# A change to a kernel

A Trainium2 kernel in raw Bass. Each change is traced through the code before it is run; then its result is given, and at the end why.

## The inputs

From the reference program:

~~~python
D_MODEL = 1024
BATCH = 1
SEQ = 256
DEPTH = 2
CTX_LEN = 256
GRID_W = 64
N_BRANCH = 3
BRANCH_W = D_MODEL // 2
RET_HEADS = 4
RET_DK = BRANCH_W // RET_HEADS
DIFF_HEADS = 4
DIFF_DV = BRANCH_W // DIFF_HEADS
DIFF_DQK = DIFF_DV // 2
MLP_GROUPS = 4
MLP_GW = BRANCH_W // MLP_GROUPS
CHUNK = 128
RET_CHUNK = 128
Q_BLOCK = 128
ROPE_BASE = 10000.0
EPS = 1e-6
KV_SIZES = (BRANCH_W, BRANCH_W, BRANCH_W, BRANCH_W)
REST_SIZES = (BRANCH_W,) * 7 + (N_BRANCH * D_MODEL,)
IN_SIZES = KV_SIZES + REST_SIZES
KV_COLS = 4 * BRANCH_W
IN_COLS = KV_COLS + 7 * BRANCH_W + N_BRANCH * D_MODEL
HEAD_DIM = 64
SB_HEADS = 8
FOX_HEADS = 8
DSA_HEADS = 8
DSA_KV_HEADS = 2
DSA_GROUP = DSA_HEADS // DSA_KV_HEADS
IDX_HEADS = 4
IDX_DIM = 64
BRANCH_WIDTH = SB_HEADS * HEAD_DIM
D_FF = 4 * D_MODEL
ROPE_THETA = 500000.0
ROT_DIM = HEAD_DIM // 4
TOPK_MAX = 256
NORM_EPS = 1e-6
COL_TOTAL = sum(COL_SIZES)
COL_SPLITS = tuple(sum(COL_SIZES[:i + 1]) for i in range(len(COL_SIZES) - 1))
def setup_inputs(seed=0):
    out = dict(first_inputs(seed))
    for name, value in second_inputs(seed + 1).items():
        if name != "x":
            out[name + "_2"] = value
    return out
def setup_inputs(seed=0):
    import zlib
    import numpy as np
    out = dict(_drawn_inputs(seed))
    spreads = {}
    factors = {'diff_lambda_k': 4.013, 'g_mix_2': 2.68, 'g_final_2': 2.712}
    for name, (base, spread) in spreads.items():
        noise = np.random.default_rng([zlib.crc32(name.encode()), seed]).standard_normal(out[name].shape)
        drawn = base * np.exp(spread * noise) if base else spread * noise
        out[name] = jnp.asarray(drawn.astype(out[name].dtype))
    for name, factor in factors.items():
        out[name] = (out[name] * factor).astype(out[name].dtype)
    return out
~~~

## The kernel

This version passes the check below. Parts that the changes do not touch are left out, as marked.

~~~python
import math
from contextlib import ExitStack, contextmanager
import numpy as np
import concourse.bass as bass
from concourse import mybir
F32, F32R, BF16, I32 = mybir.dt.float32, mybir.dt.float32r, mybir.dt.bfloat16, mybir.dt.int32
ACT, ALU, AX = mybir.ActivationFunctionType, mybir.AluOpType, mybir.AxisListType
P = 128
D = 1024
S = 256
TT = S // P
KT = D // P
CH = 512
SLAB_K = 2
MODZ, MODW, MODN = 8, 3, 256
SLOTS = 4
DEPTH = 2
# ... lines 18 to 21 left out
H1, DK1 = 4, 128
# ... lines 23 to 25 left out
ROT = DH // 8
# ... lines 27 to 37 left out
    def __call__(self, sem, n=1):
# ... lines 39 to 53 left out
def constants():
    p = np.arange(P)
    tok = np.arange(S, dtype=np.float32)
    rows, cols = (np.arange(S) // 64).astype(np.float32), (np.arange(S) % 64).astype(np.float32)
    def angles(dim):
        n = dim // 4
        inv = (np.float32(10000.0) ** (-np.arange(n, dtype=np.float32) / np.float32(n))).astype(np.float32)
        ang = np.concatenate([rows[:, None] * inv, cols[:, None] * inv], axis=-1)
        both = np.stack([np.cos(ang), np.sin(ang)], axis=1).astype(np.float32)
        return both.reshape(TT, P, 2, dim // 2).transpose(1, 0, 2, 3).reshape(P, -1)
# ... lines 64 to 68 left out
    pick = np.zeros((2, 2, 32, 4, 2, 2), np.float32)
# ... lines 70 to 73 left out
    parts = dict(
        ident=np.eye(P, dtype=np.float32), pick=pick.reshape(P, -1), rope_r=angles(DK1), rope_d=angles(DH), reach=reach,
# ... lines 76 to 89 left out
def packs(inp, parts, half):
# ... lines 91 to 94 left out
    cond = np.stack([by_part(inp["c"][0]), by_part(inp["c_ctx"])], axis=2).reshape(P, -1)
# ... lines 96 to 98 left out
    return dict(cond=cond, small=np.concatenate(small, axis=1), stage=np.concatenate(stage, axis=1),
                const=np.concatenate(list(parts.values()), axis=1), pos=by_part(inp["positions_2"][0]))
def build(nc, g, out):
    sizes = {k: v.shape[1] for k, v in constants()[0].items()}
    place = {"at": (nc.sbuf_base + 31) // 32 * 32}
    def sb_at(name, shape, dt, offset):
        return nc.alloc_sbuf_tensor_at(name, shape, dt, offset=offset)
    def sb(name, shape, dt=F32):
        size = int(np.prod(shape[1:])) * mybir.dt.size(dt)
        at = place["at"]
        place["at"] = at + (size + 31) // 32 * 32
        place[name] = at
        return sb_at(name, shape, dt, at)
    with ExitStack() as ctx:
        def sem(name):
            return ctx.enter_context(nc.semaphore(name))
# ... lines 115 to 123 left out
        modz = sb_at("modz", [P, MODZ, SLAB_K, CH], F32, zb)
# ... lines 125 to 167 left out
        fgw = sb_at("fgw", [P, TT, P // PART, PART], F32, cb + 10752)
        eb = place["at"]
        e = sb("e", [P, 2, 2, CH])
        aT = sb("aT", [P, 2, CH])
        tmp = sb_at("tmp", [P, 2, 2, 2, 3 * P], F32, eb)
# ... lines 173 to 179 stand in the diff
        starts = np.cumsum([0, *sizes.values()]).tolist()
        cst = {k: const[:, at:at + n] for (k, n), at in zip(sizes.items(), starts)}
        half = sb("half", [P, 3, P], BF16)
        ident, later, every, upto = cst["ident"], cst["later"], cst["every"], cst["upto"]
        ident16, causal16, strict16 = half[:, 0], half[:, 1], half[:, 2]
        rope_r = cst["rope_r"].rearrange("p (t c n) -> p t c n", t=TT, c=2)
        rope_d = cst["rope_d"].rearrange("p (t c n) -> p t c n", t=TT, c=2)
# ... lines 187 to 196 stand in the diff
        bmodT = small[:, sm_at[0]:sm_at[1]].rearrange("p (l k) -> p l k", l=DEPTH)
        gpreT = small[:, sm_at[1]:sm_at[2]].rearrange("p (l k) -> p l k", l=DEPTH)
        gpostT = small[:, sm_at[2]:sm_at[3]].rearrange("p (l k) -> p l k", l=DEPTH)
        bs = small[:, sm_at[3]:sm_at[4]].rearrange("p (l a) -> p l a", l=DEPTH)
# ... lines 201 to 211 left out
        lam = sb("lam", [P, 4])
        nlam = sb("nlam", [P, DEPTH])
# ... lines 214 to 224 left out
        ang = sb("ang", [P, 4, TT, ROT])
        rope_2 = sb("rope_2", [P, TT, 2, ROT])
# ... lines 227 to 233 left out
        a_banks = ctx.enter_context(nc.psum_tensor("A", [P, 4, CH], F32))
        G = [g_banks[:, i] for i in range(4)]
        A = [a_banks[:, i] for i in range(4)]
# ... lines 237 to 243 left out
        UP = [[G[0], G[1]], [A[0], A[1]]]
# ... lines 245 to 248 left out
        modz_full = [sem(f"modz_full{i}") for i in range(MODZ)]
# ... lines 250 to 255 stand in the diff
        eps_set = sem("eps_set")
        act_step, dve_step = sem("act_step"), sem("dve_step")
        silu_c = sem("silu_c")
        lg_exp, lg_ready, lam_dot, lam_exp = sem("lg_exp"), sem("lg_ready"), sem("lam_dot"), sem("lam_exp")
        ang_ready, sin_ready = sem("ang_ready"), sem("sin_ready")
        projected, evacuated, out_projected, out_evacuated = (sem(n) for n in (
            "projected", "evacuated", "out_projected", "out_evacuated"))
        mod_turned, modT_ready = sem("mod_turned"), sem("modT_ready")
# ... lines 264 to 273 left out
        state_v, state_sum, state_copied = sem("state_v"), sem("state_sum"), sem("state_copied")
# ... lines 275 to 302 left out
        FIRST = [(FL, CH), (FL + CH, NARROW), (FL + CH + NARROW, NARROW)]
# ... lines 304 to 309 stand in the diff
        LATE_SLABS = (len(LATE) + len(GATE_HOMES)) * SLOTS
# ... lines 311 to 314 left out
        def _(sp):
            w = Tally(sp)
            def slab(mat, row, col, slot, n=CH):
                sp.wait_ge(lo_ready, w(lo_ready))
                src = mat[bass.ds(row, SLAB_K * P), bass.ds(col, n)].rearrange("(k p) n -> p k n", p=P)
                sp.dma_start(raw[:, slot, :, 0:n], src).then_inc(raw_full[slot], 16)
# ... lines 321 to 326 left out
            mods = {"n": 0}
            def mod_slab():
                i = mods["n"]
                mods["n"] += 1
                l, r = divmod(i, 6 * SLOTS)
                c, q = divmod(r, SLOTS)
                src = flat["w_mod"][l * D + q * SLAB_K * P:l * D + (q + 1) * SLAB_K * P, c * CH:(c + 1) * CH]
                src = src.rearrange("(k p) n -> p k n", p=P)
                if i < 4 * SLOTS:
                    if i >= MODZ:
# ... lines 337 to 346 stand in the diff
                mod_slab()
            def merge(wb, wo, row_b, row_o):
                for u in range(6):
                    for s in range(2):
                        slab(wb, row_b + (u % 3) * W + s * SLAB_K * P, (u // 3) * CH, 2 * (u % 2) + s)
                for s0 in (0, 2):
                    for n in range(D // CH):
                        for s in range(2):
# ... lines 355 to 365 stand in the diff
                else:
                    with w.loop(4, {lo_ready.name: SLOTS}) as i:
                        chunk(flat["w_in"], l * D, i * CH)
                if full:
# ... lines 370 to 387 left out
            for t in range(TT):
                for c in range(D // CH):
                    cols = slice(c * CH, (c + 1) * CH)
                    sp.wait_ge(out_ready, w(out_ready))
                    sp.dma_start(out[0][t * P:(t + 1) * P, cols], x[:, t, cols]).then_inc(out_stored, 16)
            sp.wait_ge(out_stored, w(out_stored, 16 * TT * (D // CH)))
        @block.gpsimd
        def _(pool):
# ... lines 396 to 411 left out
        def _(act):
            w = Tally(act)
            def link(ins):
                ins.then_inc(act_step, 1)
                act.wait_ge(act_step, w(act_step))
            def split(slot, n=CH):
                act.wait_ge(raw_full[slot], w(raw_full[slot], 16))
                act.activation(whi[:, slot, :, 0:n], raw[:, slot, :, 0:n], ACT.Copy).then_inc(hi_ready, 1)
# ... lines 420 to 458 left out
            def turned_high(scale, shift, banks=HB, quarters=range(4), high=h_pairs[0]):
                for q in quarters:
                    act.wait_ge(h_turned, w(h_turned))
                    for k in range(2 * q, 2 * q + 2):
                        part = banks[q][:, (k % 2) * S:(k % 2 + 1) * S]
# ... lines 464 to 482 left out
            def square_sum(src, t, n):
                part = ss[:, 2 * n + t:2 * n + t + 1]
                act.activation(junk[:, n * CH:(n + 1) * CH], src, ACT.Square, accum_out=part).then_inc(squared, 1)
# ... lines 486 to 538 left out
            act.activation(cond[:, 8:].rearrange("p (k n) -> p k n", k=KT)[:, :, 0:2], cT[:], ACT.Silu).then_inc(silu_c, 1)
            def tables(l):
                at = 0
                for part in dist_parts[l]:
                    n = part.shape[1] * TT * S
                    act.dma_start(part[:].rearrange("p a n -> p (a n)"), g["k_dist"][:, at:at + n]).then_inc(tables_in, 16)
                    at += n
                act.dma_start(wsins[l][:], g["mlp_w_s"][l].rearrange("a i j -> i a j")).then_inc(tables_in, 16)
            def mod_copy(bank, dst, chunks=2):
                act.wait_ge(mod_used, w(mod_used, chunks * SLOTS))
                act.activation(dst[:], bank[:, 0:MODN], ACT.Copy).then_inc(mod_copied, 1)
# ... lines 550 to 552 left out
            for n, (is_x, l, full) in enumerate(PASSES):
                if n == 0:
# ... lines 555 to 559 left out
                    act.wait_ge(modT_ready, w(modT_ready))
# ... lines 561 to 568 left out
                def decays(heads, l):
                    for h in heads:
                        if h >= 2:
                            act.wait_ge(decay_built, w(decay_built))
                        act.activation(e[:, h % 2, 0], dists[l][0], ACT.Exp, scale=lg[:, l, 0, h:h + 1])
                        act.activation(e[:, h % 2, 1], dists[l][1], ACT.Exp, scale=lg[:, l, 1, h:h + 1]).then_inc(decay_exp, 1)
# ... lines 575 to 612 left out
                    pass_by(1)
# ... lines 614 to 620 stand in the diff
                    decays((0, 1), l)
# ... lines 622 to 625 left out
                def copy_states():
                    for b, bank in enumerate(STATE_BANKS[n]):
                        act.wait_ge(state_sum, w(state_sum))
                        act.activation(state[:, 2 * b:2 * b + 2].rearrange("p h d n -> p (h d n)"), bank[:], ACT.Copy,
                                       scale=DK1 ** -0.5).then_inc(state_copied, 1)
# ... lines 631 to 644 left out
                    pass_by(1)
# ... lines 646 to 664 stand in the diff
                    copy_states()
                if not full:
                    continue
                for i in range(2 * (H1 + 1)):
# ... lines 669 to 674 left out
                for i in range(m + 2):
                    if i >= 2:
# ... lines 677 to 679 left out
                        act.activation(rtmp[:, 2 + t, h * P:(h + 1) * P], G[i % 2][:, 0:P], ACT.Square,
                                       accum_out=ss[:, 8 + t * H1 + h:9 + t * H1 + h]).then_inc(diff_read, 1)
# ... lines 682 to 697 left out
                    if 1 <= i <= m:
                        j = i - 1
                        act.wait_ge(diff_turned, w(diff_turned))
                        act.activation(aT[:, j % 2, 0:nk], A[2 * (j % 2)][:, 0:nk], ACT.Copy).then_inc(diff_aT, 1)
# ... lines 702 to 730 left out
                def beside_merge(u):
# ... lines 732 to 734 left out
                        act.wait_ge(x_in, w(x_in, 16))
# ... lines 736 to 741 stand in the diff
                        decays((0, 1), 1)
# ... lines 743 to 747 left out
                def edge():
                    if n == 1:
                        act.wait_ge(modT_ready, w(modT_ready))
# ... lines 751 to 755 left out
            def layer(l):
# ... lines 757 to 773 left out
                for c, col in enumerate(SECOND):
                    evacuate((c + 1) % 2, [z2[:, t, col:col + CH] for t in range(TT)], ACT.Copy, scale,
                             beside=lambda s, c=c: copy_beside(c, s))
# ... lines 777 to 884 left out
        def _(dve):
            w = Tally(dve)
            def link(ins):
                ins.then_inc(dve_step, 1)
                dve.wait_ge(dve_step, w(dve_step))
            def norm(src):
                dve.wait_ge(rms_ready, w(rms_ready))
                link(dve.reciprocal(rstd[:, 0:TT], rms[:, 0:TT]))
                for t in range(TT):
                    dve.tensor_scalar(normed[:, t], src[:, t], rstd[:, t:t + 1], None, ALU.mult).then_inc(norm_ready, 1)
# ... lines 895 to 898 left out
            def turned_low(scale, shift, banks=HB, quarters=range(4), pairs=h_pairs):
                for q in quarters:
# ... lines 901 to 909 left out
                    else:
                        for k, part in parts:
                            ins = dve.scalar_tensor_tensor(low[:, k % 2], part, scale(k), high[:, k % 2].bitcast(F32),
                                                           ALU.mult, ALU.subtract)
                    ins.then_inc(h_split, 1)
# ... lines 915 to 927 stand in the diff
            def last_residual(src):
# ... lines 929 to 958 left out
            def split_low(dst_hi, dst_lo, banks=A):
                for n, (hi, lo) in enumerate(zip(dst_hi, dst_lo)):
                    dve.wait_ge(split_hi, w(split_hi))
                    dve.tensor_tensor(lo, banks[n % len(banks)][:], hi.bitcast(F32), ALU.subtract).then_inc(split_lo, 1)
# ... lines 963 to 972 left out
            def merge(gate, part, then_norm=None, direct=(), split=True, edge=None):
# ... lines 974 to 976 left out
                for u in range(6):
# ... lines 978 to 982 left out
                    for t in range(TT):
                        dve.wait_ge(branch_out, w(branch_out))
                        bank = G[2 * (u % 2) + t]
                        if b == 0:
                            dve.tensor_tensor(part(t, n), bank[:], gate(2 * b + n, t), ALU.mult).then_inc(merged, 1)
                        else:
                            link(dve.tensor_tensor(bank[:], bank[:], gate(2 * b + n, t), ALU.mult))
                            dve.tensor_tensor(part(t, n), part(t, n), bank[:], ALU.add).then_inc(merged, 1)
# ... lines 991 to 999 left out
            dve.memset(cond[:], 0.0).then_inc(eps_set, 1)
# ... lines 1001 to 1006 stand in the diff
                link(dve.reciprocal(den, den))
# ... lines 1008 to 1014 left out
                dve.tensor_tensor(lg[:].rearrange("p l d h -> p (l d h)"), t1, acc, ALU.subtract).then_inc(lg_ready, 1)
            def other_constants():
                dve.wait_ge(consts_in, w(consts_in, 16 * N_CONST))
                dve.wait_ge(stage_in, w(stage_in, 16 * N_STAGE))
                dve.tensor_copy(half[:].rearrange("p a n -> p (a n)"), stage[:, 0:3 * P])
                dve.tensor_copy(sumw[:, 0], later)
# ... lines 1021 to 1026 stand in the diff
                    ins = dve.tensor_scalar(ang[:, 1, t], cst["inv2"], ang[:, 0, t, 0:1], None, ALU.mult)
                link(ins)
                big = 1.5 * 2.0 ** 23
                link(dve.tensor_scalar(ang[:, 3], ang[:, 1], 1.0 / (2 * math.pi), big, ALU.mult, ALU.add))
                link(dve.tensor_scalar(ang[:, 3], ang[:, 3], big, None, ALU.subtract))
                turn = [6.28125, 0.00193500518798828125, 2 * math.pi - 6.28125 - 0.00193500518798828125]
                src = ang[:, 1]
                for c in turn:
                    link(dve.scalar_tensor_tensor(ang[:, 2], ang[:, 3], -c, src, ALU.mult, ALU.add))
                    src = ang[:, 2]
# ... lines 1037 to 1054 stand in the diff
                        dve.wait_ge(decay_exp, w(decay_exp))
                        dve.tensor_tensor(e[:, h % 2, 0], e[:, h % 2, 0], dists[l][2], ALU.mult)
                        link(dve.tensor_tensor(e[:, h % 2, 1], e[:, h % 2, 1], dists[l][3], ALU.mult))
# ... lines 1058 to 1064 stand in the diff
                    decays((1,), l)
                def state_values():
                    dve.wait_ge(reach_ready, w(reach_ready))
                    for h in range(H1):
# ... lines 1069 to 1075 left out
                def state_values_from_bank():
                    homes = z[:, :, RQ:RQ + 4 * W].rearrange("p b (a n) -> p b a n", a=2)
                    dve.wait_ge(reach_ready, w(reach_ready))
                    for t in range(TT):
                        values = G[2 + t][:].rearrange("p (b a n) -> p b a n", b=2, a=2)
                        for d in range(2):
                            at = (t * 2 + d) * DK1
                            reach = reachv[:, 2 * t, d].rearrange("p (b a) -> p b a", a=2).unsqueeze(3)
                            ins = dve.tensor_tensor(homes[:, :, :, at:at + DK1], values, reach.to_broadcast([P, 2, 2, DK1]), ALU.mult)
                    ins.then_inc(state_v, H1)
# ... lines 1086 to 1094 left out
                    continue
# ... lines 1096 to 1106 stand in the diff
                                                             (DQ, 2 * H1, rope_d))):
                        v = z[:, :, col:col + W].rearrange("p t (h c n) -> p t h c n", h=heads, c=2)
                        for t in range(TT):
# ... lines 1110 to 1117 left out
                            dve.tensor_tensor(v[:, t, :, 0], x1, s2, ALU.subtract)
                            dve.tensor_tensor(v[:, t, :, 1], x2, s1, ALU.add).then_inc(rope_done, 1)
# ... lines 1120 to 1130 stand in the diff
                    dve.wait_ge(evacuated, w(evacuated, 5 * TT))
# ... lines 1132 to 1134 left out
                for i in range(H1 + 1):
# ... lines 1136 to 1141 stand in the diff
                            dve.wait_ge(ret_cross, w(ret_cross))
# ... lines 1143 to 1147 left out
                            for t in range(TT):
                                part = e[:, h % 2, 1, t * P:(t + 1) * P]
# ... lines 1150 to 1156 left out
                        if is_x:
                            part = e[:, h % 2, 1, 0:TT * P].rearrange("p (t n) -> p t n", t=TT)
                            dve.tensor_tensor(res, inner, part, ALU.add).then_inc(ret_read, 1)
# ... lines 1160 to 1166 left out
                dve.wait_ge(ret_read, w(ret_read, H1))
                m = H1 * TT
                nk = 2 * S if is_x else S
                def mix(i):
# ... lines 1171 to 1174 left out
                    dve.scalar_tensor_tensor(e[:, i % 2, 0, 0:nk], e[:, i % 2, 1, 0:nk], rsum[:, i % 2, 1:2], e[:, i % 2, 0, 0:nk],
                                             ALU.mult, ALU.add).then_inc(diff_mixed, 1)
# ... lines 1177 to 1203 left out
                for b, at in ((0, 0), (2, 8)):
                    ob = o[:, b].rearrange("p t (h n) -> p (t h) n", h=H1)
                    dve.tensor_tensor(ob, ob, rstd[:, at:at + 8].unsqueeze(2).to_broadcast([P, 8, P]), ALU.mult).then_inc(dve_step, 1)
                dve.wait_ge(dve_step, w(dve_step, 2))
# ... lines 1208 to 1229 left out
            dve.wait_ge(sin_ready, w(sin_ready))
            def layer(l):
# ... lines 1232 to 1252 left out
                dve.memset(fgw[:], 0.0).then_inc(dve_step, 1)
                dve.wait_ge(dve_step, w(dve_step))
# ... lines 1255 to 1367 left out
        def _(pe):
# ... lines 1369 to 1397 left out
            def turn_heads(blocks):
                count = (len(blocks) + 1) // 2
# ... lines 1400 to 1406 left out
                pe.wait_ge(turned_copied, w(turned_copied, min(count, 4)))
            def turn_split(srcs, bank=0, settle=True):
                count = len(srcs) // 2
# ... lines 1410 to 1417 left out
                if settle:
                    pe.wait_ge(split_lo, w(split_lo, min(count, 4)))
# ... lines 1420 to 1460 left out
            mods = {"n": 0}
# ... lines 1462 to 1485 stand in the diff
                    slot = 2 * (u % 2) + s
# ... lines 1487 to 1532 left out
            for n, (is_x, l, full) in enumerate(PASSES):
                if n == 0:
                    pe.wait_ge(silu_c, w(silu_c))
                    for c in range(4):
                        if c == 3:
                            pe.wait_ge(ident_in, w(ident_in, 16))
                            pe.wait_ge(norm_ready, w(norm_ready, TT))
                            turn_tokens(normed, HB, range(4))
# ... lines 1541 to 1547 stand in the diff
                else:
                    pe.wait_ge(h_split, w(h_split))
# ... lines 1550 to 1553 left out
                for c in range(2):
                    if n in (1, 2):
                        pe.wait_ge(out_evacuated, w(out_evacuated, TT))
# ... lines 1557 to 1564 stand in the diff
                        ins = pe.transpose(A[0][:, b * P:(b + 1) * P], wsins[l][:, b], ident)
# ... lines 1566 to 1573 stand in the diff
                        for t in range(TT):
                            values = e[:, h % 2, t, h // 2 * 2 * DK1:(h // 2 + 1) * 2 * DK1] if full else z[:, h // 2, (RQ, DQ)[h % 2]:(RQ, DQ)[h % 2] + W].rearrange(
# ... lines 1576 to 1590 left out
                def beside_values(c, s):
# ... lines 1592 to 1600 stand in the diff
                            head_group(g)
                if n == 2:
# ... lines 1603 to 1606 left out
                    for s in range(SLOTS):
                        slab(G[2:4], *h, s)
                        if s == 0:
                            turn_ws()
                            pe.wait_ge(norm_ready, w(norm_ready, TT))
                            pe.wait_ge(state_copied, w(state_copied))
                        elif s < SLOTS - 1:
                            if s == 1:
                                pe.wait_ge(state_copied, w(state_copied))
# ... lines 1616 to 1624 left out
                elif is_x:
                    for c in range(4):
                        banks = G[2 * (c % 2):2 * (c % 2) + 2]
                        pe.wait_ge(rope_done, w(rope_done, TT))
                        if n == 1 and c == 0:
# ... lines 1630 to 1652 stand in the diff
                    sum_states()
# ... lines 1654 to 1660 stand in the diff
                                            start=True, stop=True)
                        ins.then_inc(ret_scores, 1)
                        if is_x:
                            if i >= 2:
                                pe.wait_ge(cross_read, w(cross_read))
                            for t in range(TT):
# ... lines 1667 to 1672 stand in the diff
                        late_slab(2 * i + b, G[2:4])
# ... lines 1674 to 1683 left out
                m = H1 * TT
                late = 2 * (H1 + 1)
                for i in range(m + 1):
                    if i < m:
# ... lines 1688 to 1693 stand in the diff
                            keys = [cdkT, dkT] if is_x else [cdkT]
# ... lines 1695 to 1727 left out
                while late < LATE_SLABS - 2:
                    late_slab(late, G[2:4])
# ... lines 1730 to 1735 stand in the diff
                late_slab(late + 1, G[2:4])
                merge(out_projected if n == 3 else projected, lambda t, k: z[:, t, Y_HOMES[k // 4] + k % 4 * P:Y_HOMES[k // 4] + (k % 4 + 1) * P],
                      modG[:, l, :, 0:1] if is_x else modG[:, l, :, 1:2], True,
                      edge=(lambda: turn_tokens(normed, HB_EDGE, (0, 1))) if n < 2 else None)
            pe.wait_ge(gains_in, w(gains_in, 16))
            def layer(l):
# ... lines 1742 to 1777 left out
                def rows(h):
# ... lines 1779 to 1788 left out
                part = fgw[:].rearrange("p t n a -> p t (n a)")
                pe.matmul(OUT[1][:, 0:S], part[:, 0], upto[:, 0:S], start=True, stop=False, skip_group_check=True)
                pe.matmul(OUT[1][:, P:S], part[:, 1], upto[:, 0:P], start=False, stop=True, skip_group_check=True).then_inc(cum_out, 1)
# ... lines 1792 to 1820 left out
                def head_values(j):
# ... lines 1822 to 1824 left out
                    for s in range(TT):
                        for b in range(2):
# ... lines 1827 to 1830 left out
                            else:
                                ins = pe.matmul(out[rows(b), P:S], v, weights[:, b, S:3 * P], start=False, stop=True,
                                                skip_group_check=True)
                    if p % 2 == 1:
                        ins.then_inc(heads_out, 1)
                def running_sum(j):
                    bank, parts = PAIR[j % 2], tmpr[:, j % 2]
                    pe.wait_ge(sb_soft, w(sb_soft))
                    for b in range(2):
                        for n in (1, 0):
                            pe.matmul(bank[:, b, 0:3 * P], sumw[:, 0], parts[:, n, b], start=False, stop=False,
                                      skip_group_check=True)
# ... lines 1843 to 1945 left out
~~~

## The check

Each version is built for the chip and then run in the instruction-level simulator with its race detector on. The run must end, and the outputs must be finite and agree with the reference within bounds. A version can fail by a data race, a semaphore race, a deadlock, NaN or inf, wrong values, a read of memory that it has not written, or a refusal by the build. The simulator fills memory that was never written with NaN and refuses most reads of bytes that still belong to an earlier tile. The race detector takes semaphore waits and drains, with what follows from them, as order. Queue order serves between TensorE's matmuls and transposes, except in the row-tile case below; on another engine it does not order a compute instruction's write after an earlier compute instruction's read, whatever the distance. It also counts as data races, when nothing orders them, two engines on one PSUM bank and 32-partition quadrant, reads included; two matmuls from different row tiles of one tiling mode into one bank and quadrant; and two Pool instructions in which different Q7 cores both read or both write the same 16 partitions, the cores being counted from each operand's start partition. A wait on an engine's compute instruction covers its earlier compute instructions. Most reads of SBUF or PSUM bytes last written under another tensor's name are refused, padding included.

## Change 1, to the kernel above

~~~diff
--- before.py
+++ after.py
@@ -173,7 +173,7 @@
         tmpr = sb_at("tmpr", [P, 2, 2, 2, 3 * P], F32R, eb)
         sumw = sb("sumw", [P, 2, P], F32R)
         gate2_5 = sb("gate2_5", [P, TT, CH])
-        modkept = [sb_at(f"modkept{m}", [P, MODN], F32, place["gate2_5"] + m * MODN * 4) for m in range(3)]
+        modacc = sb_at("modacc", [P, 2, CH], F32, place["gate2_5"])
         modT = sb("modT", [P, 2, KT, 2])
         wsT = sb("wsT", [P, 4, P])
         const = sb("const", [P, sum(sizes.values())])
@@ -187,10 +187,10 @@
         pick = cst["pick"].rearrange("p (c a) -> p c a", a=2)
         modw = sb("modw", [P, MODW, SLAB_K, CH])
         modrow = sb_at("modrow", [P, MODN], F32, eb)
-        moddrop = sb_at("moddrop", [P, MODN], F32, place["aT"])
         cT = sb("cT", [P, KT, 2])
         cond = sb("cond", [P, 8 + KT * 32])
         modG = sb("modG", [P, DEPTH, KT, 2])
+        modsum = sb("modsum", [P, 2 * SLOTS, CH // P, 2])
         n_small = DEPTH * (24 + 8 + 8 + 4 + 8 + 8 + 8 + NF)
         small = sb("small", [P, n_small])
         sm_at = np.cumsum([0, DEPTH * 24, DEPTH * 8, DEPTH * 8, DEPTH * 4, DEPTH * 8, DEPTH * 8, DEPTH * 8]).tolist()
@@ -250,6 +250,7 @@
         modw_full = [sem(f"modw_full{i}") for i in range(MODW)]
         mod_used, mod_copied = sem("mod_used"), sem("mod_copied")
         gate_ready = sem("gate_ready")
+        modw_used, rows_turned, rows_summed = sem("modw_used"), sem("rows_turned"), sem("rows_summed")
         gate_copied, squared = sem("gate_copied"), sem("squared")
         raw_full = [sem(f"raw_full{i}") for i in range(SLOTS)]
         hi_ready, lo_ready, weights_used = sem("hi_ready"), sem("lo_ready"), sem("weights_used")
@@ -304,6 +305,8 @@
         SECOND = [QA, KA, QB, KB, VA]
         BESIDE = {(2, 1): (0,), (2, 2): (1,), (3, 0): (2,), (3, 1): (3,), (3, 2): (4,), (3, 3): (5,),
                   (4, 0): (8, 9), (4, 1): (10, 11, 12), (4, 2): (6, 7)}
+        MOD_BESIDE = {0: (3, 4, 5, 12, 13, 14, 15, 21, 23, 25, 27, 32, 33, 34, 35, 37), 1: (3, 4, 5, 14, 17, 18, 22, 23),
+                      3: (3, 4, 5, 22, 22, 26, 26, 27)}
         LATE = [MV, RG, DG, MU, MG]
         GATE_HOMES = [RK, RQ, DKc, DQ, RV, DV]
         Y_HOMES = [RG, DG]
@@ -337,10 +340,8 @@
                         sp.wait_ge(mod_used, w(mod_used))
                     sp.dma_start(modz[:, i % MODZ], src).then_inc(modz_full[i % MODZ], 16)
                 else:
-                    if i == 4 * SLOTS + MODW:
-                        w(mod_used, MODZ)
                     if i >= 4 * SLOTS + MODW:
-                        sp.wait_ge(mod_used, w(mod_used))
+                        sp.wait_ge(modw_used, w(modw_used))
                     sp.dma_start(modw[:, i % MODW], src).then_inc(modw_full[i % MODW], 16)
             sp.dma_start(cT[:].rearrange("p k a -> p (k a)"), g["p_cond"]).then_inc(cond_in, 16)
             for _ in range(4 * SLOTS):
@@ -355,11 +356,10 @@
                             slab(wo, row_o + (s0 + s) * SLAB_K * P, n * CH, 2 * n + s)
             for n, (is_x, l, full) in enumerate(PASSES):
                 if full:
-                    beside = (range(3, 3 + 6 * SLOTS), range(3 + 2 * SLOTS, 3 + 4 * SLOTS), (), ())[n]
                     for c, col in enumerate([RK, RQ, DKc, DQ, RV, DV] + LATE):
                         for s in range(SLOTS):
                             slab(flat["w_in"], l * D + s * SLAB_K * P, col, s)
-                            if c * SLOTS + s in beside:
+                            for _ in range(MOD_BESIDE[n].count(c * SLOTS + s)):
                                 mod_slab()
                     for c in range(3 * D // CH):
                         chunk(flat["w_in"], l * D, MG + W + c * CH)
@@ -614,7 +614,6 @@
                 else:
                     evacuate(1, columns(z, RQ if full else RV), ACT.Copy)
                 if n == 0:
-                    mod_copy(A[2], moddrop)
                     copy_ws()
                     act.wait_ge(lg_ready, w(lg_ready))
                     act.wait_ge(tables_in, w(tables_in, 16 * N_TABLE[l]))
@@ -646,19 +645,12 @@
                 else:
                     evacuate(1, columns(z, DQ) if full else ctx_values, ACT.Copy, beside=None if full else beside_ctx_dv)
                 if n == 0:
-                    mod_copy(A[3], modkept[0])
                     act.wait_ge(lam_dot, w(lam_dot))
                     act.activation(lam[:], lam[:], ACT.Exp).then_inc(lam_exp, 1)
-                    act.wait_ge(ang_ready, w(ang_ready))
-                    act.activation(rope_2[:, :, 0, :], ang[:, 3], ACT.Sin)
-                    act.activation(rope_2[:, :, 1, :], ang[:, 2], ACT.Sin).then_inc(sin_ready, 1)
-                if n == 1:
-                    mod_copy(A[0], modkept[2])
                 if full:
                     evacuate(0, columns(z, RV), ACT.Copy, beside=beside_rv)
                     evacuate(1, columns(z, DV) if is_x else ctx_values, ACT.Copy, beside=beside_dv)
                     if n == 0:
-                        mod_copy(A[2], modkept[1])
                         act.dma_start(x[:], g["x"][0].rearrange("(t p) d -> p t d", p=P)).then_inc(x_in, 16)
                 late_dst = [columns(z, c) for c in LATE + GATE_HOMES]
                 if n == 0:
@@ -736,6 +728,9 @@
                     if u == 2 and n < 2:
                         norm(cx if is_x else x)
                     if u == 3 and n == 1:
+                        act.wait_ge(ang_ready, w(ang_ready))
+                        act.activation(rope_2[:, :, 0, :], ang[:, 3], ACT.Sin)
+                        act.activation(rope_2[:, :, 1, :], ang[:, 2], ACT.Sin).then_inc(sin_ready, 1)
                         reach(1)
                         act.wait_ge(tables_in, w(tables_in, 16 * N_TABLE[1]))
                     if u == 5 and n == 1:
@@ -915,13 +910,46 @@
             def token_scale():
                 dve.wait_ge(rms_ready, w(rms_ready))
                 dve.reciprocal(rstd[:, 0:TT], rms[:, 0:TT]).then_inc(rstd_ready, 1)
-            def gate_rows(bank, at, l):
-                link(dve.tensor_tensor(modG[:, l], mod_ps(bank, KT, at), bmodT[:, l, 2 * KT:].unsqueeze(2).to_broadcast([P, KT, 2]), ALU.add))
+            mods = {"n": 0}
+            def mod_accs(c):
+                return [(a, A[2 + a], modacc[:, a]) for a in range(2)] if c < 6 else [(0, A[c - 4], modacc[:, c - 6])]
+            def mod_slab():
+                i = mods["n"]
+                mods["n"] += 1
+                c, q = divmod(i, SLOTS)
+                slot = (4 * SLOTS + i) % MODW
+                dve.wait_ge(modw_full[slot], w(modw_full[slot], 16))
+                for kk in range(SLAB_K):
+                    k = q * SLAB_K + kk
+                    part = modw[:, slot, kk]
+                    for a, bank, kept in mod_accs(c):
+                        row = cond[:, 8 + 32 * k + a:9 + 32 * k + a]
+                        if k == 0:
+                            ins = dve.tensor_scalar(bank[:], part, row, None, ALU.mult)
+                        else:
+                            ins = dve.scalar_tensor_tensor(kept if k == KT - 1 else bank[:], part, row, bank[:], ALU.mult, ALU.add)
+                    if kk < SLAB_K - 1:
+                        link(ins)
+                ins.then_inc(modw_used, 1)
+                dve.wait_ge(modw_used, w(modw_used))
+            def mod_slabs(count):
+                for _ in range(count):
+                    mod_slab()
+            def sum_rows(c):
+                dve.wait_ge(rows_turned, w(rows_turned))
+                for a, bank, _ in mod_accs(c):
+                    ins = dve.tensor_reduce(modsum[:, c, :, a], bank[:].rearrange("p (j k) -> p j k", k=P), AX.X, ALU.add)
+                ins.then_inc(rows_summed, 1)
+                dve.wait_ge(rows_summed, w(rows_summed))
+            def gate_rows(c, l):
+                link(dve.tensor_tensor(modG[:, l], mod_rows(c, 2), bmodT[:, l, 2 * KT:].unsqueeze(2).to_broadcast([P, KT, 2]), ALU.add))
                 return dve.tensor_tensor(modG[:, l], modG[:, l], gpostT[:, l].unsqueeze(2).to_broadcast([P, KT, 2]), ALU.mult)
             def mod_ps(bank, n, at=0):
                 return bank[:, 2 * at:2 * (at + n)].rearrange("p (k a) -> p k a", a=2)
-            def shift_scale(bank, l):
-                link(dve.tensor_tensor(modT[:].rearrange("p c k a -> p (c k) a"), mod_ps(bank, 2 * KT),
+            def mod_rows(c, count):
+                return modsum[:, c:c + count].rearrange("p c j a -> p (c j) a")
+            def shift_scale(rows, l):
+                link(dve.tensor_tensor(modT[:].rearrange("p c k a -> p (c k) a"), rows,
                                        bmodT[:, l, 0:2 * KT].unsqueeze(2).to_broadcast([P, 2 * KT, 2]), ALU.add))
                 return dve.scalar_tensor_tensor(modT[:, 1], modT[:, 1], 1.0, gpreT[:, l].unsqueeze(2).to_broadcast([P, KT, 2]),
                                                 ALU.add, ALU.mult)
@@ -1001,6 +1029,7 @@
             def decay_rates():
                 link(dve.tensor_copy(lgt[:, 0], logits))
                 dve.scalar_tensor_tensor(lgt[:, 1], lgt[:, 0], -1.0, lgt[:, 0], ALU.mult, ALU.max).then_inc(lg_ready, 1)
+                mod_slabs(4)
                 dve.wait_ge(lg_exp, w(lg_exp))
                 u, den, t1, t2_, acc = lgt[:, 2], lgt[:, 3], lgt[:, 4], lgt[:, 5], lgt[:, 3]
                 link(dve.tensor_scalar(den, u, 2.0, None, ALU.add))
@@ -1021,6 +1050,12 @@
                 dve.tensor_copy(sumw[:, 1], every)
                 link(dve.tensor_tensor(dq, dq, dk, ALU.mult))
                 dve.tensor_reduce(lam[:], dq, AX.X, ALU.add).then_inc(lam_dot, 1)
+                dve.wait_ge(lam_exp, w(lam_exp))
+                for l in range(DEPTH):
+                    start = 0.8 - 0.6 * math.exp(-0.3 * l)
+                    link(dve.tensor_tensor(nlam[:, l:l + 1], lam[:, 2 * l + 1:2 * l + 2], lam[:, 2 * l:2 * l + 1], ALU.subtract))
+                    link(dve.tensor_scalar(nlam[:, l:l + 1], nlam[:, l:l + 1], -start, None, ALU.add))
+            def angles():
                 pos = ang[:, 0, :, 0]
                 link(dve.tensor_copy(pos, posi[:]))
                 for t in range(TT):
@@ -1037,18 +1072,13 @@
                 link(dve.tensor_scalar(ang[:, 2], ang[:, 2], math.pi, -math.pi, ALU.min, ALU.max))
                 link(dve.scalar_tensor_tensor(ang[:, 3], ang[:, 2], -1.0, ang[:, 2], ALU.mult, ALU.max))
                 dve.tensor_scalar(ang[:, 3], ang[:, 3], -1.0, math.pi / 2, ALU.mult, ALU.add).then_inc(ang_ready, 1)
-                dve.wait_ge(lam_exp, w(lam_exp))
-                for l in range(DEPTH):
-                    start = 0.8 - 0.6 * math.exp(-0.3 * l)
-                    link(dve.tensor_tensor(nlam[:, l:l + 1], lam[:, 2 * l + 1:2 * l + 2], lam[:, 2 * l:2 * l + 1], ALU.subtract))
-                    link(dve.tensor_scalar(nlam[:, l:l + 1], nlam[:, l:l + 1], -start, None, ALU.add))
             dve.wait_ge(ctx_in, w(ctx_in, 16))
             norm(cx)
             dve.wait_ge(params_in, w(params_in, 16))
             for n, (is_x, l, full) in enumerate(PASSES):
                 if n == 0:
                     dve.wait_ge(mod_turned, w(mod_turned))
-                    shift_scale(A[0], l).then_inc(modT_ready, 1)
+                    shift_scale(mod_ps(A[0], 2 * KT), l).then_inc(modT_ready, 1)
                     dve.wait_ge(modT_ready, w(modT_ready))
                 def decays(heads, l):
                     for h in heads:
@@ -1058,7 +1088,10 @@
                         dve.tensor_tensor(decay[:, h], e[:, h % 2, 0], e[:, h % 2, 1], ALU.add).then_inc(decay_built, 1)
                 stream_low(n, (range(4), (2, 3), (2, 3), (3,))[n])
                 if n == 0:
+                    dve.memset(modsum[:], 0.0).then_inc(dve_step, 1)
+                    dve.wait_ge(dve_step, w(dve_step))
                     decay_rates()
+                    sum_rows(0)
                 if n == 1:
                     residual(cx)
                 if n == 3:
@@ -1096,11 +1129,13 @@
                 if n == 0:
                     dve.wait_ge(tables_in, w(tables_in, 16 * N_TABLE[l]))
                     decays((0, 1), l)
-                    dve.wait_ge(mod_turned, w(mod_turned))
-                    gate_rows(A[1], 0, l).then_inc(gate_ready, 1)
+                    mod_slabs(2)
+                    decays((2, 3), l)
+                    mod_slabs(2)
+                    other_constants()
+                    sum_rows(1)
+                    gate_rows(0, l).then_inc(gate_ready, 1)
                     dve.wait_ge(gate_ready, w(gate_ready))
-                    decays((2, 3), l)
-                    other_constants()
                 dve.wait_ge(evacuated, w(evacuated, 2 * TT if n < 3 else 0))
                 if is_x:
                     for c, (col, heads, table) in enumerate(((RK, H1, rope_r), (RQ, H1, rope_r), (DKc, 2 * H1, rope_d),
@@ -1120,11 +1155,19 @@
                         dve.wait_ge(rope_done, w(rope_done, TT))
                         if n == 3 and c in (0, 2):
                             decays((2 + c // 2,), l)
+                        if n == 1 and c == 2:
+                            mod_slabs(1)
+                            sum_rows(4)
+                        mod_slabs((1, 2, 2, 2)[c] if n == 1 else (0, 0, 2, 6)[c])
                     if n == 1:
-                        dve.wait_ge(mod_turned, w(mod_turned))
-                        shift_scale(A[2], 1).then_inc(modT_ready, 1)
-                        gate_rows(A[2], 2 * KT, 1).then_inc(gate_ready, 1)
+                        sum_rows(5)
+                        shift_scale(mod_rows(2, 4), 1).then_inc(modT_ready, 1)
                         dve.wait_ge(modT_ready, w(modT_ready))
+                        angles()
+                    if n == 3:
+                        sum_rows(6)
+                        sum_rows(7)
+                        gate_rows(6, 1).then_inc(gate_ready, 1)
                         dve.wait_ge(gate_ready, w(gate_ready))
                     dve.wait_ge(evacuated, w(evacuated, 2 * TT))
                 else:
@@ -1136,6 +1179,13 @@
                     if i < H1:
                         dve.wait_ge(ret_scores, w(ret_scores))
                         dve.tensor_tensor(e[:, i % 2, 0], A[i % 2][:], decay[:, i], ALU.mult).then_inc(ret_weights, 1)
+                    if n == 0:
+                        if i == 0:
+                            dve.wait_ge(state_copied, w(state_copied, 2))
+                        if i in (2, 4):
+                            sum_rows(1 + i // 2)
+                        if i < H1:
+                            mod_slabs(2)
                     if i >= 1:
                         h = i - 1
                         if is_x:
@@ -1462,24 +1512,29 @@
             def mod_slab(bank):
                 i = mods["n"]
                 mods["n"] += 1
-                c = i // SLOTS
-                c, last = (c, 3) if c < 4 else (c % 2, 1)
-                ring, full, size = (modz, modz_full, MODZ) if i < 4 * SLOTS else (modw, modw_full, MODW)
-                q = i % SLOTS
-                pe.wait_ge(full[i % size], w(full[i % size], 16))
+                c, q = divmod(i, SLOTS)
+                pe.wait_ge(modz_full[i % MODZ], w(modz_full[i % MODZ], 16))
                 for h in range(2):
                     for kk in range(SLAB_K):
                         at = 32 * (2 * h + kk)
                         ins = pe.matmul(bank[at:at + 32, 0:MODN], cond[:, 8 + 32 * (q * SLAB_K + kk) - 2 * c:][:, 0:32],
-                                        ring[:, i % size, kk, h * MODN:(h + 1) * MODN], start=q == 0 and c == 0,
-                                        stop=q == SLOTS - 1 and c == last, skip_group_check=True)
+                                        modz[:, i % MODZ, kk, h * MODN:(h + 1) * MODN], start=i == 0,
+                                        stop=i == 4 * SLOTS - 1, skip_group_check=True)
                 ins.then_inc(mod_used, 1)
-            def mod_turn(bank, at, src, chunks=2, last=True):
-                turned_rows = bank[:, at:at + 8 * chunks].rearrange("p (c j a) -> p j c a", j=2, a=2)
+            def mod_turn(bank, src):
+                turned_rows = bank[:, 0:32].rearrange("p (c j a) -> p j c a", j=2, a=2)
                 for j in range(2):
-                    ins = pe.matmul(turned_rows[:, j], src[:, j * P:(j + 1) * P], pick[:, 0:2 * chunks], start=True, stop=True)
-                if last:
-                    ins.then_inc(mod_turned, 1)
+                    ins = pe.matmul(turned_rows[:, j], src[:, j * P:(j + 1) * P], pick[:], start=True, stop=True)
+                ins.then_inc(mod_turned, 1)
+            def turn_rows(used, rows=2):
+                pe.wait_ge(modw_used, w(modw_used, used))
+                for a in range(rows):
+                    for j in range(CH // P):
+                        ins = pe.transpose(A[2 + a][:, j * P:(j + 1) * P], modacc[:, a, j * P:(j + 1) * P], ident)
+                    if used > SLOTS:
+                        ins.then_inc(rows_turned, 1)
+                if used == SLOTS:
+                    ins.then_inc(rows_turned, 1)
             def branch(u):
                 b = u % 3
                 for s in range(2):
@@ -1541,7 +1596,7 @@
                         for s in range(SLOTS):
                             mod_slab(G[0])
                     pe.wait_ge(mod_copied, w(mod_copied))
-                    mod_turn(A[0], 0, modrow, 4)
+                    mod_turn(A[0], modrow)
                 elif n < 3:
                     pe.wait_ge(h_split, w(h_split, 2))
                     turn_tokens(normed, HB_EDGE, (2, 3))
@@ -1557,8 +1612,6 @@
                     pe.wait_ge(evacuated, w(evacuated, TT))
                     for s in range(SLOTS):
                         slab(G[2 * c:2 * c + 2], *h, s, fresh=c == 0 and (n == 0 or s >= 2), ready=rope_in if is_x else projected)
-                        if n == 0:
-                            mod_slab(A[2])
                 def turn_ws():
                     pe.wait_ge(tables_in, w(tables_in, 16 * N_TABLE[l]))
                     for b in range(4):
@@ -1566,8 +1619,6 @@
                     ins.then_inc(ws_turned, 1)
                 if n == 0:
                     turn_ws()
-                    pe.wait_ge(mod_copied, w(mod_copied))
-                    mod_turn(A[1], 0, moddrop)
                 def sum_states():
                     for h in range(H1):
                         pe.wait_ge(state_v, w(state_v))
@@ -1592,9 +1643,6 @@
                     if c == 2:
                         if s == 0 and n == 0:
                             pe.wait_ge(wsT_ready, w(wsT_ready))
-                            pe.wait_ge(gate_ready, w(gate_ready))
-                        if s == 0 and n == 1:
-                            pe.wait_ge(mod_copied, w(mod_copied))
                         head_group(s)
                     if c == 3:
                         for g in ((4,), (5,), (6, 7), ())[s]:
@@ -1630,23 +1678,20 @@
                             pe.wait_ge(x_updated, w(x_updated))
                         for s in range(SLOTS):
                             slab(banks, *h_pairs, s, ready=rope_in if c < 2 else projected)
-                            if n == 1 and c < 2:
-                                mod_slab(A[0])
                             beside_values(c, s)
-                            if n == 1 and c == 2 and s == 1:
-                                for b in range(3):
-                                    mod_turn(A[2], 16 * b, modkept[b], last=b == 2)
+                            if n == 1 and (c, s) in ((1, 2), (3, 1)):
+                                turn_rows(SLOTS)
+                            if n == 3 and (c, s) == (3, 3):
+                                turn_rows(2 * SLOTS)
                 else:
                     for c in range(4):
                         pe.wait_ge(evacuated, w(evacuated, TT))
                         for s in range(SLOTS):
                             slab(G[2 * (c % 2):2 * (c % 2) + 2], *h_pairs, s)
-                            mod_slab(A[3] if c < 2 else A[2])
                             beside_values(c, s)
-                if n == 1:
-                    pe.wait_ge(gate_ready, w(gate_ready))
-                if n == 0:
-                    pe.wait_ge(mod_copied, w(mod_copied))
+                            if (c, s) in ((0, 1), (2, 3)):
+                                turn_rows(SLOTS)
+                pe.wait_ge(rows_summed, w(rows_summed, 2))
                 rkT, rqT, dkT, dqT = (tT[:, a] for a in range(4))
                 pe.wait_ge(turned_copied, w(turned_copied, 2))
                 if n == 0:
@@ -1654,7 +1699,8 @@
                 for i in range(H1 + 1):
                     if n == 0 and i == 1:
                         pe.wait_ge(state_copied, w(state_copied, 2))
-                        pe.wait_ge(mod_copied, w(mod_copied))
+                    if n == 0 and i == 4:
+                        turn_rows(SLOTS)
                     if i < H1:
                         for j in range(TT):
                             ins = pe.matmul(A[i % 2][:, j * S:(j + 1) * S], rkT[:, i, j * P:(j + 1) * P], rqT[:, i],
@@ -1667,6 +1713,8 @@
                                 ins = pe.matmul(A[2 + i % 2][:, t * S:(t + 1) * S], rqT[:, i, t * P:(t + 1) * P],
                                                 state[:, i].rearrange("p d n -> p (d n)"), start=True, stop=True)
                             ins.then_inc(ret_cross, 1)
+                    if n == 0 and i == 2:
+                        turn_rows(SLOTS)
                     if i == 0:
                         pe.wait_ge(evacuated, w(evacuated, 2 * TT))
                     for b in range(2):
@@ -1688,6 +1736,8 @@
                         h, t = divmod(i, TT)
                         if i == 1 and is_x:
                             pe.wait_ge(cross_read, w(cross_read, 2))
+                        if i == 1 and n == 0:
+                            pe.wait_ge(rows_summed, w(rows_summed, 2))
                         for b in range(2):
                             half_p = slice(b * DH, (b + 1) * DH)
                             bank = A[2 * (i % 2) + b]
@@ -1730,6 +1780,8 @@
                     late += 1
                 pe.wait_ge(diff_read, w(diff_read, 4))
                 pe.wait_ge(branches_ready, w(branches_ready, 3))
+                if n in (0, 3):
+                    pe.wait_ge(gate_ready, w(gate_ready))
                 turn_split(branch_tiles(BRANCH_KS[0:8]), settle=False)
                 late_slab(late, G[2:4])
                 turn_split(branch_tiles(BRANCH_KS[8:12]), 4, settle=False)
~~~

### Trace

1. Hunks in order.
 - SBUF: `modkept` becomes `modacc` [P,2,CH] on `gate2_5`. `moddrop` goes and `modsum` [P,8,4,2] is new.
 - Semaphores: `modw_used`, `rows_turned` and `rows_summed` are added.
 - SP: `MOD_BESIDE` places the 32 late modulation slabs, and the `modw` ring is freed by `modw_used`.
 - ACT: four `mod_copy` calls go, and the Sin pair moves to merge u == 3 of n == 1.
 - DVE: `mod_slab` accumulates in A[2]/A[3]; `sum_rows`, `mod_rows` and a separate `angles()` appear; `gate_rows` of layer 1 moves to n == 3.
 - PE: `mod_slab` serves only `modz`, `turn_rows` transposes `modacc`, and waits are swapped.

2. Slab counts. SP issues 16 slabs first. `MOD_BESIDE` then gives 16 + 8 + 8 = 32, so 48 in all, i = 16..47. DVE takes 4+2+2 and 4·2 in n=0, which is 16. In n=1 it takes 1+2+(1+2)+2 = 8, and in n=3 2+6 = 8. The totals agree per pass.

3. Ring `modw`. SP uses slot i % 3 and DVE uses `(4 * SLOTS + i) % MODW`, the same slot. i = 16, 17, 18 go without a wait. i = 19 waits for `modw_used` 1, i = 31 for 13, i = 47 for 29. Each value means the slot's former slab was consumed, because the increment is on the last instruction and the k steps before it are linked. `modw_full[slot]` has one DMA in flight, so 16 means landed.

4. Arithmetic. Partition p gathers w[k·128+p, n]·cond over k = 0..7. The last step writes `kept`. Four transposes put features on partitions, and the reduction over 128 columns gives feature j·128+partition. Layer 0's chunks 4 and 5 are c = 0, 1; layer 1's six are c = 2..7. So `gate_rows(0, 0)`, `mod_rows(2, 4)` and `gate_rows(6, 1)` pick the right ones. For c ≥ 6 only a = 0 is computed, and a = 1 reads the memset zeros of `modsum`; only n == 3, an x pass, uses `modG[:, 1]`. Is `pick[:]` a different width? `pick` holds 4·2·2 = 16 columns, the earlier `0:8` of c by 2, so it is unchanged.

5. Legality. `tensor_scalar` reads SBUF and writes fp32 PSUM. `scalar_tensor_tensor` has one tensor input in PSUM, within the one-PSUM-input limit that the Trainium skill's PSUM page states. `modacc` is 2·512·4 = 4096 bytes, exactly `gate2_5`. `modsum` adds 256 bytes; the total cannot be formed.

6. First write of A[2] in n == 0. Could it overtake DVE's own reads of the HB banks in `stream_low`? The `memset(modsum)` with its `dve_step` wait follows those reads and covers them. `low` is computed from `high`, so ACT's reads are earlier too. `cond` was written before `silu_c`, which PE awaited before `mod_turned`, which DVE awaited.

7. Within a slab, a = 0 and a = 1 touch different banks and each k ends in `link` or the `modw_used` wait. `turn_rows` waits for `modw_used`, so PE overwrites A[2]/A[3] only after DVE's last read, and reads a finished `modacc`. DVE touches the banks again only after `rows_turned`. With used = 8, each a increments separately: `sum_rows(6)` reads A[2] while PE writes A[3], different banks.

8. Deadlock in n == 0, first turn. ACT waits for the second `lg_ready`, which now stands behind `mod_slabs(4)`. Its fourth slab, i = 19, is issued after weight slab 12, which needs raw slot 0 free, that is `lo_ready` for slab 8. The body of `evacuate` is left out. Its `beside(s)` argument and PE's wait for `evacuated` two chunks later fit splitting chunk c+1 while chunk c is evacuated; then slabs 8..11 are split before ACT stops. PE's turn at (0,1) needs the same.

9. Next turns of n == 0. DVE slabs 4, 5, 6 come beside weight slabs 13..15, needing splits 9..11. Slab 7 comes beside 21, needing split 17, which belongs to the evacuation of DQ before ACT's `lam_dot` wait. PE's turn at (2,3) waits for 8, and neither `other_constants` nor `lam_exp` needs PE beyond that.

10. Retention loop of n == 0. DVE trip 0 waits for both `state_copied`, then takes the slabs beside 23 and 25; trip 1 takes 27 and 32. PE has finished late slabs 0..3 at i = 2, so slab 28 can be split and 32 issued. Turn i == 2 waits for 12 and follows the scores that DVE needs first. For i == 4 the sixteenth comes beside 37, needing split 33, whose predecessor 29 PE used at i = 2. PE's scores stay in A[0]/A[1]. The difference phase takes A[2]/A[3] at i == 1 behind `rows_summed` 2.

11. n == 1. The fourth slab comes beside 14 (split 10), and PE's turn is after slab 14. DVE reaches it after the DKc rope, on which `(1, 2)` has no hold. The eighth comes beside 23 (split 19); PE's turn (3,1) is after slab 21. n == 3: the last comes beside 27 (split 23), with PE past (3,3), whose matmuls are issued. i = 43 and 44 both at 22 wait for 25 and 26, given by the two slabs after c == 2. No cycle shows.

12. Waits removed. The `gate_ready` and `mod_copied` waits before head groups guarded A[1] and A[0] against modulation work that no longer exists there. Do head groups touch A[2] or A[3] beside the new accumulation? Their body is left out. In the earlier n == 0, A[2] was accumulated through c = 3 and A[3] was not awaited until after c = 3, so groups there used neither. A different choice for n = 1 cannot be excluded. `rows_summed` 2 precedes the cross products into A[2]/A[3]. The branch for n == 2 is partly left out; a non-full pass has no scores, so the unconditional wait should not be met.

13. Consumers. `gate_ready` now has increments in n = 0 and 3, awaited before both merges; n = 1 uses layer 0. `modT_ready` still comes before the edge of n = 1. `ang` is finished before DVE's loop of n = 1, and ACT's Sin waits for `ang_ready`. `rope_2` is guarded by `sin_ready`.

14. Weighing. No printed line gives a fault. The riskiest new access is DVE's accumulation in A[2]/A[3] beside PE's work, closed by `dve.wait_ge(rows_turned, ...)`, `pe.wait_ge(modw_used, ...)` and `pe.wait_ge(rows_summed, w(rows_summed, 2))`. Remaining doubt lies in the left-out `evacuate` (a deadlock) and head-group banks (a race). The forecast is a pass.

Verdict before the run: it passes the check (chance of passing: 77 in 100).

### Result

The version passed the check. It also gave the right result on a Trainium2 chip.

## Why change 1 passed

A near version failed with a data race:

~~~text
RaceCondition: Single-core race (core 0)
WRITE(modw_110) without proper synchronization with prior op READ(modw_110) which is DVE instruction #29, but this WRITE is only synchronized with DVE instructions through #27. The current op is SDMA packets on HWDGE queue of SP (qSPDynamicHW) engines 0,1,2,3,4,5,6,7,8,9,10,11,12,13,14,15 (#33 on engine 0).
[cut]
~~~

From that version to this one:

~~~diff
--- before.py
+++ after.py
@@ -918,8 +918,9 @@
                 mods["n"] += 1
                 c, q = divmod(i, SLOTS)
-                dve.wait_ge(modw_full[i % MODW], w(modw_full[i % MODW], 16))
+                slot = (4 * SLOTS + i) % MODW
+                dve.wait_ge(modw_full[slot], w(modw_full[slot], 16))
                 for kk in range(SLAB_K):
                     k = q * SLAB_K + kk
-                    part = modw[:, i % MODW, kk]
+                    part = modw[:, slot, kk]
                     for a, bank, kept in mod_accs(c):
                         row = cond[:, 8 + 32 * k + a:9 + 32 * k + a]
~~~

The easiest place to break is the pairing of SP and DVE on the three slots of `modw`. SP counts from the start of the modulation stream, so its first slab for this ring is i = 16, and `modw[:, i % MODW]` puts it in slot 1. i = 17 goes to slot 2 and i = 18 to slot 0. DVE's own count starts at 0, and `slot = (4 * SLOTS + i) % MODW` adds the missing 16, so its first slab is slot 1 as well. The n-th `modw_used` then frees exactly the slot that SP fills next: i = 19 waits for 1 and overwrites slot 1.

The near version read `modw[:, i % MODW, kk]`. Its first slab came from slot 0 and its second from slot 1. Once `modw_used` reached 1, SP was free to refill slot 1, and nothing ordered that refill after DVE's read of slot 1 for its second slab. The message says so: a WRITE of `modw_110` by an SP DMA, ordered with DVE only through #27, against the READ in DVE #29. That the pair is i = 19 against DVE's second slab is likely, since no slot is printed.

The deciding rule, that a refill must be ordered after the read of the same bytes, comes from the check's race detector and the message. The A[2]/A[3] handover is held by `modw_used`, `rows_turned` and `rows_summed`.

The trace in hindsight. The forecast was right. Step 3 decided it: it compared SP's slot with DVE's and found them equal, the very point on which the near version failed, though without working out that the first slab lies in slot 1.

The counts 16 + 8 + 8 = 32 and the waits 1, 13 and 29 recount correctly.

Steps 8 and 9 leaned on the left-out body of `evacuate`, step 12 on the left-out head groups and n == 2 branch. The pass settles these for the checker: no deadlock and no bank race. The increments of `rows_summed` also fit step 12: eight in all, and PE waits for 2 + 2 in n = 0, 2 in n = 1 and 2 in n = 3, leaving none for n = 2.

To carry over. When the consumer of a DMA ring moves to another engine with its own counter, compute the slot of the first transfer on both sides, including any offset from an earlier ring, and check that each release frees the slot that the producer fills next.
